# Two-layer recurrent trunk: gated linear recurrences, then chunked delta-rule state mixing

A Trainium2 kernel in Tile, and a series of changes to it. Each change is traced through the code, then its result is given.

The first layer loops over eight channel blocks with `rg_block` and `hg_block`, whose input projections run as three matmuls over high and low float32r parts, and `out_proj` with `fin0` adds the result to `x`, which is then stored in `h1d`. The second layer precomputes the first LoRA layer, the gate and the receptance into the DRAM tiles `lod`, `gd` and `rd`. It then runs 32 units, two time halves of sixteen head pairs, through the software pipeline `stage_x`, `stage_g`, `stage_a`, `stage_b`, `stage_s` and `stage_n`. TensorE accumulates in eight PSUM banks shared out by tags, VectorE and ScalarE evacuate them, GpSimd helps to combine, and DMAs move tiles through DRAM. Ordering comes from tracked tile accesses and from slots granted at first write, with a few manual edges through `after`.

## The inputs

The reference program's inputs, by name, type and shape:

~~~text
x: float32 [1, 1024, 1024]
ab_norm_g: float32 [1, 1024]
ab_w_in: float32 [1, 1024, 6144]
rg_conv_w: float32 [1, 4, 1024]
rg_conv_b: float32 [1, 1024]
rg_w_a: float32 [1, 8, 128, 128]
rg_b_a: float32 [1, 1024]
rg_w_x: float32 [1, 8, 128, 128]
rg_b_x: float32 [1, 1024]
rg_lambda: float32 [1, 1024]
hg_lb_logits: float32 [2, 1024]
hg_norm_g: float32 [1, 128]
ab_w_out: float32 [1, 2048, 1024]
c_norm_g: float32 [1, 1024]
c_mu: float32 [1, 6, 1024]
c_w_r: float32 [1, 1024, 2048]
c_w_k: float32 [1, 1024, 2048]
c_w_v: float32 [1, 1024, 2048]
c_w_g: float32 [1, 1024, 2048]
c_w0: float32 [1, 2048]
c_w1: float32 [1, 1024, 64]
c_w2: float32 [1, 64, 2048]
c_a0: float32 [1, 2048]
c_a1: float32 [1, 1024, 64]
c_a2: float32 [1, 64, 2048]
c_k_k: float32 [1, 2048]
c_k_a: float32 [1, 2048]
c_r_k: float32 [1, 32, 64]
c_lnx_g: float32 [1, 2048]
c_lnx_b: float32 [1, 2048]
c_w_o: float32 [1, 2048, 1024]
final_g: float32 [1024]
~~~

## The kernel

This version passes the check below.

~~~python
import math
from contextlib import ExitStack
import concourse.bass as bass
import concourse.tile as tile
from concourse import mybir
from concourse.masks import make_identity
from concourse._compat import with_exitstack
F32 = mybir.dt.float32
F32R = mybir.dt.float32r
U32 = mybir.dt.uint32
AF = mybir.ActivationFunctionType
ALU = mybir.AluOpType
AX = mybir.AxisListType
PSUM = bass.MemoryType.PSUM
DRAM = bass.MemoryType.DRAM
P = 128
T = 1024
D = 1024
TH = 512
NK = D // P
NCH = TH // 64
NPAIR = 16
KAPPA = math.exp(-0.5)
@with_exitstack
def trunk_kernel(ctx: ExitStack, tc: tile.TileContext, I, out, dbg=None):
    nc = tc.nc
    V, S, G, PE = nc.vector, nc.scalar, nc.gpsimd, nc.tensor
    mult, add, sub = ALU.mult, ALU.add, ALU.subtract
    cp = ctx.enter_context(tc.tile_pool(name="cp", bufs=1))
    big = ctx.enter_context(tc.tile_pool(name="big", bufs=16))
    wp = ctx.enter_context(tc.tile_pool(name="wp", bufs=3))
    pp = ctx.enter_context(tc.tile_pool(name="pp", bufs=1, space=PSUM))
    dp = ctx.enter_context(tc.tile_pool(name="dp", bufs=1, space=DRAM))
    def pg(name):
        return pp.tile([P, 512], F32, tag="g", bufs=2, name=name)
    def pm(name):
        return pp.tile([P, 512], F32, tag="m", bufs=2, name=name)
    def pq_(name):
        return pp.tile([P, 512], F32, tag="q", bufs=2, name=name)
    def ph_(name):
        return pp.tile([P, 512], F32, tag="h", bufs=1, name=name)
    def py_(name):
        return pp.tile([P, 512], F32, tag="y", bufs=1, name=name)
    def after(later, earlier):
        tc.add_manual_dep(later.ins, earlier.ins.name,
                          mybir.DependencyInfo(mybir.DependencyClass.NoSync, mybir.DependencyReason.DATA),
                          reason="order of activation tables")
    setup = ExitStack()
    tp = setup.enter_context(tc.tile_pool(name="tp", bufs=1))
    ident = cp.tile([P, P], F32, name="ident")
    make_identity(nc, ident)
    onesr = cp.tile([P, P], F32R, name="onesr")
    bdr = cp.tile([P, P], F32R, name="bdr")
    triu = cp.tile([P, P], F32, name="triu")
    rwm = cp.tile([P, P], F32, name="rwm")
    cols = cp.tile([P, 4], F32, name="cols")
    G.memset(cols[:, 0:1], 1e-6)
    G.memset(cols[:, 1:2], 64e-5)
    G.memset(cols[:, 2:3], 0.0)
    eps6, epsgn = cols[:, 0:1], cols[:, 1:2]
    sm64 = cp.tile([P, TH], F32, name="sm64")
    G.memset(sm64, 1.0)
    V.tensor_copy(onesr, sm64[:, 0:P])
    G.memset(sm64.rearrange("p (c t) -> p c t", t=64)[:, :, 0:1], 0.0)
    G.memset(triu, 1.0)
    strict = tp.tile([P, P], F32, name="strict")
    G.affine_select(out=strict, in_=triu, compare_op=ALU.is_ge, fill=0.0, base=-1,
                    pattern=[[1, P]], channel_multiplier=-1)
    G.affine_select(out=triu, in_=triu, compare_op=ALU.is_ge, fill=0.0, base=0,
                    pattern=[[1, P]], channel_multiplier=-1)
    for b in (0, 64):
        V.tensor_copy(rwm[b:b + 64, 0:64], strict[b:b + 64, b:b + 64])
        V.tensor_copy(rwm[b:b + 64, 64:128], triu[b:b + 64, b:b + 64])
    tmpc = tp.tile([P, P], F32, name="tmpc")
    G.memset(tmpc, 0.0)
    G.memset(tmpc[0:64, 0:64], 1.0)
    G.memset(tmpc[64:128, 64:128], 1.0)
    V.tensor_copy(bdr, tmpc)
    cent = cp.tile([P, P], F32, name="cent")
    V.scalar_tensor_tensor(cent, tmpc, -1.0 / 64, ident, op0=mult, op1=add)
    groups = [
        [("ab_norm_g", 8), ("rg_conv_w", 32), ("rg_conv_b", 8), ("rg_b_a", 8), ("rg_b_x", 8),
         ("rg_lambda", 8), ("hg_lb_logits", 16), ("hg_norm_g", 1)],
        [("c_norm_g", 8), ("c_mu", 48), ("c_w0", 16), ("c_a0", 16), ("c_k_k", 16)],
        [("c_k_a", 16), ("c_r_k", 16), ("c_lnx_g", 16), ("c_lnx_b", 16)],
    ]
    prm = {}
    for gi, grp in enumerate(groups):
        n = sum(r for _, r in grp)
        rows = tp.tile([P, P], F32, name=f"rows{gi}")
        r0 = 0
        for name, r in grp:
            a = I[name]
            flat = a.flatten_outer_dims() if len(a.shape) > 2 else a
            if name == "c_r_k":
                src = flat.rearrange("(r two) d -> r (two d)", two=2)
            elif name == "hg_norm_g":
                src = flat
            else:
                src = flat.rearrange("o (n p) -> (o n) p", p=P)
            nc.sync.dma_start(rows[r0:r0 + r, :], src)
            r0 += r
        ps = pm(f"prm_ps{gi}")
        PE.transpose(ps[:, :n], rows[:n, :], ident[:n, :n])
        pt = cp.tile([P, P], F32, name=f"prm{gi}")
        V.tensor_copy(pt[:, :n], ps[:, :n])
        r0 = 0
        for name, r in grp:
            prm[name] = pt[:, r0:r0 + r]
            r0 += r
    setup.close()
    lam = prm["rg_lambda"]
    small = cp.tile([P, 12, 8], F32, name="small")
    e_, y_, y2, hh, sp8, spn8, q0, q1, lb, omlb, q2, q3 = (small[:, i, :] for i in range(12))
    S.activation(e_, lam, AF.Abs)
    S.activation(e_, e_, AF.Exp, scale=-1.0)
    V.tensor_scalar(y_, e_, 2.0, None, op0=add)
    V.reciprocal(y_, y_)
    V.tensor_tensor(y_, y_, e_, op=mult)
    V.tensor_tensor(y2, y_, y_, op=mult)
    V.tensor_scalar(hh, y2, 1.0 / 17, 1.0 / 15, op0=mult, op1=add)
    for c in (13, 11, 9, 7, 5, 3, 1):
        V.tensor_tensor(hh, hh, y2, op=mult)
        V.tensor_scalar(hh, hh, 1.0 / c, None, op0=add)
    V.tensor_tensor(hh, hh, y_, op=mult)
    V.tensor_scalar(q0, lam, -1.0, 0.0, op0=mult, op1=ALU.max)
    V.scalar_tensor_tensor(q0, hh, 2.0, q0, op0=mult, op1=add)
    V.tensor_scalar(sp8, q0, 8.0, None, op0=mult)
    V.tensor_scalar(spn8, q0, -8.0, None, op0=mult)
    lg = prm["hg_lb_logits"]
    V.tensor_tensor(q1, lg[:, 0:8], lg[:, 8:16], op=ALU.max)
    V.tensor_tensor(q2, lg[:, 0:8], q1, op=sub)
    V.tensor_tensor(q3, lg[:, 8:16], q1, op=sub)
    S.activation(q2, q2, AF.Exp)
    S.activation(q3, q3, AF.Exp)
    V.tensor_tensor(q3, q3, q2, op=add)
    V.reciprocal(q3, q3)
    V.tensor_tensor(lb, q2, q3, op=mult)
    V.tensor_scalar(omlb, lb, -1.0, 1.0, op0=mult, op1=add)
    eye = cp.tile([P, 8, 32], F32, name="eye")
    G.memset(eye, 0.0)
    for g in range(4):
        for s_ in range(8):
            G.memset(eye[g * 32:(g + 1) * 32, s_, 4 * s_ + g:4 * s_ + g + 1], 1.0)
    kam1 = cp.tile([P, 16], F32, name="kam1")
    V.tensor_scalar(kam1, prm["c_k_a"], -1.0, 1.0, op0=mult, op1=add)
    y0d = dp.tile([16, P, T], F32, name="y0d")
    h1d = dp.tile([T, D], F32, name="h1d")
    u1d = dp.tile([2, P, NK, TH], F32, name="u1d")
    rd = dp.tile([2, NPAIR, P, TH], F32, name="rd")
    gd = dp.tile([2, NPAIR, P, TH], F32, name="gd")
    y1d = dp.tile([16, P, T], F32, name="y1d")
    lod = dp.tile([2, 2, P, TH], F32, name="lod")
    def load_w(src, k, c, name):
        k2 = k // 2
        v = src.rearrange("(k p) c -> p k c", p=P)
        hs, ls = [], []
        for q in range(2):
            ks = slice(q * k2, (q + 1) * k2)
            st = wp.tile([P, k2, c], F32, tag="wst", bufs=2, name=f"wst_{name}")
            nc.sync.dma_start(st, v[:, ks])
            h, l = wsplit(st, k2, c, name)
            hs += [h[:, i] for i in range(k2)]
            ls += [l[:, i] for i in range(k2)]
        return hs, ls
    def wsplit(st, k2, c, name):
        h = wp.tile([P, k2, c], F32R, tag="wH", bufs=3, name=f"wH_{name}")
        l = wp.tile([P, k2, c], F32R, tag="wL", bufs=3, name=f"wL_{name}")
        G.tensor_scalar(h, st, 1.0, None, op0=mult)
        V.tensor_tensor(l, st, h.bitcast(F32), op=sub)
        return h, l
    def xtiles(name):
        return ([big.tile([P, TH], F32R, tag="xH", name=f"{name}H{k}") for k in range(NK)],
                [big.tile([P, TH], F32R, tag="xL", name=f"{name}L{k}") for k in range(NK)])
    def gemm(ps, w, xh, xl):
        h, l = w
        for k in range(NK):
            PE.matmul(ps, h[k], xh[k], start=(k == 0), stop=False)
            PE.matmul(ps, h[k], xl[k], start=False, stop=False)
            PE.matmul(ps, l[k], xh[k], start=False, stop=(k == NK - 1))
    def rms_rstd(pool, ss, n, width, name):
        v = pool.tile([P, n], F32, tag="rs_v", bufs=2, name=f"rsv_{name}")
        r = pool.tile([P, n], F32, tag="rs_r", bufs=2, name=f"rsr_{name}")
        t = pool.tile([P, n], F32, tag="rs_t", bufs=2, name=f"rst_{name}")
        V.tensor_scalar(v, ss, 1.0 / width, 1e-6, op0=mult, op1=add)
        S.activation(r, v, AF.Sqrt)
        V.reciprocal(r, r)
        V.tensor_tensor(t, r, r, op=mult)
        V.tensor_tensor(t, t, v, op=mult)
        V.tensor_scalar(t, t, -0.5, 1.5, op0=mult, op1=add)
        V.tensor_tensor(r, r, t, op=mult)
        return r
    def split(pool, x, shape, tag, name, bufs=2):
        h = pool.tile(shape, F32R, tag=tag + "h", bufs=bufs, name=f"{name}_h")
        l = pool.tile(shape, F32R, tag=tag + "l", bufs=bufs, name=f"{name}_l")
        S.copy(h, x)
        G.tensor_tensor(l, x, h.bitcast(F32), op=sub)
        return h, l
    def out_proj(hf, yd, W, finish):
        yH, yL = [], []
        for g in range(2):
            yh, yl = xtiles("y")
            yH += yh
            yL += yl
        for q in range(16):
            st = wp.tile([P, TH], F32, tag="wst", bufs=2, name="yst")
            nc.scalar.dma_start(st, yd[q, :, hf * TH:(hf + 1) * TH])
            S.copy(yH[q], st)
            V.tensor_tensor(yL[q], st, yH[q].bitcast(F32), op=sub)
        for dq in range(4):
            acc = [pg(f"acc{i}") for i in range(2)]
            for kp in range(4):
                wh, wl = load_w(W[kp * 512:(kp + 1) * 512, dq * 256:(dq + 1) * 256], 4, 256, "o")
                for j in range(4):
                    kt = kp * 4 + j
                    for tb in range(4):
                        ts_ = slice(tb * P, (tb + 1) * P)
                        o = acc[tb // 2][:, (tb % 2) * 256:(tb % 2) * 256 + 256]
                        PE.matmul(o, yH[kt][:, ts_], wh[j], start=(kt == 0 and tb % 2 == 0), stop=False,
                                  skip_group_check=True)
                        PE.matmul(o, yH[kt][:, ts_], wl[j], start=False, stop=False, skip_group_check=True)
                        PE.matmul(o, yL[kt][:, ts_], wh[j], start=False, stop=(kt == 15), skip_group_check=True)
            for tb in range(4):
                finish(tb, slice(dq * 256, (dq + 1) * 256), acc[tb // 2][:, (tb % 2) * 256:(tb % 2) * 256 + 256])
    x2 = I["x"].flatten_outer_dims()
    uH, uL = [], []
    with tc.tile_pool(name="pre", bufs=1) as pre:
        for hf in range(2):
            ss = pre.tile([P, 4], F32, tag="ss", bufs=2, name=f"ss{hf}")
            xts = []
            for tb in range(4):
                xt = pre.tile([P, D], F32, tag="xt", bufs=6, name=f"xt{tb}")
                r0 = hf * TH + tb * P
                (nc.sync if tb % 2 else nc.scalar).dma_start(xt, x2[r0:r0 + P, :])
                jk = pre.tile([P, D], F32, tag="jk", bufs=2, name="jk")
                S.activation(jk, xt, AF.Square, accum_out=ss[:, tb:tb + 1])
                xts.append(xt)
            rstd = rms_rstd(pre, ss, 4, D, f"x{hf}")
            for tb in range(4):
                V.tensor_scalar(xts[tb], xts[tb], rstd[:, tb:tb + 1], None, op0=mult)
            uh, ul = xtiles("u")
            for k in range(NK):
                ps = pm("xT")
                for tb in range(4):
                    PE.transpose(ps[:, tb * P:(tb + 1) * P], xts[tb][:, k * P:(k + 1) * P], ident)
                gk = prm["ab_norm_g"][:, k:k + 1]
                S.activation(uh[k], ps, AF.Copy, scale=gk)
                V.scalar_tensor_tensor(ul[k], ps, gk, uh[k].bitcast(F32), op0=mult, op1=sub)
            uH.append(uh)
            uL.append(ul)
    Win = I["ab_w_in"][0]
    l0 = ctx.enter_context(ExitStack())
    w0 = l0.enter_context(tc.tile_pool(name="w0", bufs=1))
    def W0(tag, name=None, bufs=1, shape=(P, TH), dtype=F32):
        return w0.tile(list(shape), dtype, tag=tag, bufs=bufs, name=name or tag)
    sm128 = W0("sm128")
    G.memset(sm128, 1.0)
    G.memset(sm128.rearrange("p (c t) -> p c t", t=128)[:, :, 0:1], 0.0)
    scs = [W0(f"sc{i}") for i in range(2)]
    for s_ in scs:
        G.memset(s_, 0.0)
    h_prev = {}
    hg_state = {}
    def wblock(c0, name):
        return load_w(Win[:, c0:c0 + P], NK, P, name)
    def rg_block(n):
        wxa = wblock(n * P, "xa")
        wa = W0("wa", bufs=2, shape=(P, P))
        wx = W0("wx", bufs=2, shape=(P, P))
        nc.scalar.dma_start(wa, I["rg_w_a"][0, n])
        nc.scalar.dma_start(wx, I["rg_w_x"][0, n])
        cw, cb = prm["rg_conv_w"], prm["rg_conv_b"]
        xprev = None
        cg = []
        for hf in range(2):
            pxa = pg("pxa")
            gemm(pxa, wxa, uH[hf], uL[hf])
            xp = W0("xp", bufs=2, shape=(P, TH + 3))
            if hf == 0:
                G.memset(xp[:, 0:3], 0.0)
            else:
                G.tensor_scalar(xp[:, 0:3], xprev[:, TH:TH + 3], 1.0, None, op0=mult)
            S.copy(xp[:, 3:3 + TH], pxa)
            xprev = xp
            c = W0("c", bufs=2)
            V.tensor_scalar(c, xp[:, 3:3 + TH], cw[:, 24 + n:25 + n], cb[:, n:n + 1], op0=mult, op1=add)
            for j in (2, 1, 0):
                V.scalar_tensor_tensor(c, xp[:, j:j + TH], cw[:, 8 * j + n:8 * j + n + 1], c, op0=mult, op1=add)
            cg.append(c)
        hprev = None
        wga = wblock(1024 + n * P, "ga")
        for hf in range(2):
            c = cg[hf]
            pr = pm("pr")
            PE.matmul(pr, wa, c, start=True, stop=True)
            pi = pm("pi")
            PE.matmul(pi, wx, c, start=True, stop=True)
            pga = pg("pga")
            gemm(pga, wga, uH[hf], uL[hf])
            r = W0("s1", bufs=2)
            gi = W0("s2", bufs=2)
            S.activation(r, pr, AF.Sigmoid, bias=prm["rg_b_a"][:, n:n + 1])
            S.activation(gi, pi, AF.Sigmoid, bias=prm["rg_b_x"][:, n:n + 1])
            sg = W0("sg", bufs=2)
            S.activation(sg, pga, AF.Sigmoid)
            V.tensor_tensor(sg, pga, sg, op=mult)
            th = W0("th")
            S.activation(th, r, AF.Tanh, scale=sp8[:, n:n + 1])
            S.activation(r, r, AF.Exp, scale=spn8[:, n:n + 1])
            a2 = W0("a2")
            S.activation(a2, r, AF.Square)
            V.scalar_tensor_tensor(th, a2, 1.0, th, op0=add, op1=mult)
            S.activation(th, th, AF.Sqrt)
            G.tensor_tensor(c, c, gi, op=mult)
            V.tensor_tensor(c, c, th, op=mult)
            h = W0("h", bufs=2)
            V.tensor_tensor_scan(h, r, c, 0.0 if hf == 0 else hprev[:, TH - 1:TH], op0=mult, op1=add)
            hprev = h
            y = W0("y", bufs=2)
            G.tensor_tensor(y, h, sg, op=mult)
            nc.sync.dma_start(y0d[n, :, hf * TH:(hf + 1) * TH], y)
    def hg_block(n):
        lbc, omc = lb[:, n:n + 1], omlb[:, n:n + 1]
        wf = wblock(3072 + n * P, "f")
        keep = []
        for hf in range(2):
            pf = pg("pf")
            gemm(pf, wf, uH[hf], uL[hf])
            s1 = W0("s1", bufs=2)
            s2 = W0("s2", bufs=2)
            S.activation(s1, pf, AF.Sigmoid)
            S.activation(s2, pf, AF.Sigmoid, scale=-1.0)
            V.tensor_scalar(s1, s1, omc, lbc, op0=mult, op1=add)
            S.activation(s1, s1, AF.Ln)
            cum = W0("th")
            V.tensor_tensor_scan(cum, sm128, s1, 0.0, op0=mult, op1=add)
            cm = W0("cm", bufs=2)
            c4 = cum.rearrange("p (b t) -> p b t", t=P)
            V.tensor_tensor(cm.rearrange("p (b t) -> p b t", t=P), c4,
                            c4[:, :, 63:64].broadcast_to([P, 4, P]), op=sub)
            dmid = W0("dmid", bufs=2, shape=(P, 4))
            S.activation(dmid, c4[:, :, 63], AF.Exp)
            ep = W0("ep", bufs=2)
            S.activation(ep, cm, AF.Exp)
            S.activation(cm, cm, AF.Exp, scale=-1.0)
            V.scalar_tensor_tensor(cm, s2, omc, cm, op0=mult, op1=mult)
            dec = W0("dec", bufs=2, shape=(P, 4))
            V.tensor_copy(dec, ep.rearrange("p (b t) -> p b t", t=P)[:, :, P - 1])
            keep.append((cm, ep, dmid, dec))
        wq = wblock(2048 + n * P, "q")
        for hf in range(2):
            pq = pg("pq")
            gemm(pq, wq, uH[hf], uL[hf])
            ep = keep[hf][1]
            V.tensor_tensor(ep, pq, ep, op=mult)
        wv = wblock(4096 + n * P, "v")
        vts = []
        for hf in range(2):
            pv = pg("pv")
            gemm(pv, wv, uH[hf], uL[hf])
            vT = W0("vT")
            S.copy(vT, pv)
            pt = pm("vt")
            for b in range(4):
                PE.transpose(pt[:, b * P:(b + 1) * P], vT[:, b * P:(b + 1) * P], ident)
            vt = W0("vt", bufs=2)
            S.copy(vt, pt)
            vts.append(vt)
        wg = wblock(5120 + n * P, "gb")
        st = None
        for hf in range(2):
            cm, qd, dmid, dec = keep[hf]
            vt = vts[hf]
            pt = pm("kt")
            for b in range(4):
                PE.transpose(pt[:, b * P:(b + 1) * P], cm[:, b * P:(b + 1) * P], ident)
            kt = W0("kt")
            V.tensor_copy(kt, pt)
            psc = pm("psc")
            for b in range(4):
                bs = slice(b * P, (b + 1) * P)
                PE.matmul(psc[:, bs], cm[:, bs], qd[:, bs], start=True, stop=True)
            sc = scs[hf]
            V.copy_predicated(sc.rearrange("p (b t) -> p b t", t=P),
                              triu.bitcast(U32).unsqueeze(1).broadcast_to([P, 4, P]),
                              psc.rearrange("p (b t) -> p b t", t=P))
            pkv = pq_("pkv")
            for b in range(4):
                bs = slice(b * P, (b + 1) * P)
                PE.matmul(pkv[:, bs], kt[:, bs], vt[:, bs], start=True, stop=True)
            po = pq_("po")
            for b in range(4):
                bs = slice(b * P, (b + 1) * P)
                first = hf == 0 and b == 0
                sm = None
                if not first:
                    sm = W0("sm", bufs=2, shape=(P, P))
                    G.tensor_scalar(sm, st, dmid[:, b:b + 1], None, op0=mult)
                PE.matmul(po[:, bs], vt[:, bs], sc[:, bs], start=True, stop=first)
                if not first:
                    PE.matmul(po[:, bs], sm, qd[:, bs], start=False, stop=True)
                nst = W0("st", bufs=3, shape=(P, P))
                if first:
                    V.tensor_scalar(nst, pkv[:, bs], dec[:, b:b + 1], None, op0=mult)
                else:
                    V.tensor_tensor(nst, pkv[:, bs], sm, op=add)
                    V.tensor_scalar(nst, nst, dec[:, b:b + 1], None, op0=mult)
                st = nst
            pgb = pg("pgb")
            gemm(pgb, wg, uH[hf], uL[hf])
            sg = W0("sg", bufs=2)
            S.activation(sg, pgb, AF.Sigmoid)
            V.scalar_tensor_tensor(sg, pgb, prm["hg_norm_g"][:, 0:1], sg, op0=mult, op1=mult)
            sq = W0("a2")
            S.activation(sq, po, AF.Square)
            sqh, sql = split(w0, sq, [P, TH], "sq", "sq", bufs=1)
            pvr = pm("pvr")
            PE.matmul(pvr, onesr, sqh, start=True, stop=False)
            PE.matmul(pvr, onesr, sql, start=False, stop=True)
            S.activation(sq, pvr, AF.Ln, scale=1.0 / P, bias=eps6)
            S.activation(sq, sq, AF.Exp, scale=-0.5)
            V.tensor_tensor(sq, po, sq, op=mult)
            y = W0("y", bufs=2)
            G.tensor_tensor(y, sq, sg, op=mult)
            nc.sync.dma_start(y0d[8 + n, :, hf * TH:(hf + 1) * TH], y)
    for n in range(8):
        rg_block(n)
        hg_block(n)
    l0.close()
    with tc.tile_pool(name="e0", bufs=1) as e0:
        for hf in range(2):
            ht = e0.tile([P, 4, D], F32, tag="ht", bufs=1, name=f"ht{hf}")
            for tb in range(4):
                r0 = hf * TH + tb * P
                nc.scalar.dma_start(ht[:, tb, :], x2[r0:r0 + P, :])
            def fin0(tb, cs, acc):
                V.tensor_tensor(ht[:, tb, cs], acc, ht[:, tb, cs], op=add)
            out_proj(hf, y0d, I["ab_w_out"][0], fin0)
            ss = e0.tile([P, 4], F32, tag="ss", bufs=2, name=f"ss1{hf}")
            for tb in range(4):
                r0 = hf * TH + tb * P
                nc.sync.dma_start(h1d[r0:r0 + P, :], ht[:, tb, :])
                jk = e0.tile([P, D], F32, tag="jk", bufs=2, name="jk")
                S.activation(jk, ht[:, tb, :], AF.Square, accum_out=ss[:, tb:tb + 1])
            rstd = rms_rstd(e0, ss, 4, D, f"h{hf}")
            hs = []
            for tb in range(4):
                hh_ = e0.tile([P, D], F32, tag="hs", bufs=4, name=f"hs{tb}")
                V.tensor_scalar(hh_, ht[:, tb, :], rstd[:, tb:tb + 1], None, op0=mult)
                hs.append(hh_)
            for k in range(NK):
                ps = pm("hT")
                for tb in range(4):
                    PE.transpose(ps[:, tb * P:(tb + 1) * P], hs[tb][:, k * P:(k + 1) * P], ident)
                uk = e0.tile([P, TH], F32, tag="uk", bufs=3, name="uk")
                S.activation(uk, ps, AF.Copy, scale=prm["c_norm_g"][:, k:k + 1])
                nc.sync.dma_start(u1d[hf, :, k, :], uk)
    if dbg is not None and "h1" in dbg:
        nc.sync.dma_start(dbg["h1"], h1d)
        return
    sper = cp.tile([P, NPAIR, 64], F32, name="sper")
    def shifted(pool, hf, k, tu="u", td="dl"):
        u = pool.tile([P, TH + 1], F32, tag=tu, bufs=2 if tu == "u" else 1, name="u")
        nc.sync.dma_start(u[:, 1:], u1d[hf, :, k, :])
        if hf == 0:
            G.memset(u[:, 0:1], 0.0)
        else:
            nc.sync.dma_start(u[:, 0:1], u1d[0, :, k, TH - 1:TH])
        dl = pool.tile([P, TH], F32, tag=td, bufs=1, name="dl")
        G.tensor_tensor(dl, u[:, 0:TH], u[:, 1:TH + 1], op=sub)
        return u[:, 1:TH + 1], dl
    def mix(x, u, dl, i, k, xh, xl):
        V.scalar_tensor_tensor(x, dl, prm["c_mu"][:, i * 8 + k:i * 8 + k + 1], u, op0=mult, op1=add)
        S.copy(xh, x)
        G.tensor_tensor(xl, x, xh.bitcast(F32), op=sub)
    with tc.tile_pool(name="gr", bufs=1) as gr:
        ws = []
        for w1 in ("c_w1", "c_a1"):
            hs, ls = [], []
            v = I[w1][0].rearrange("(k p) c -> p k c", p=P)
            for q in range(2):
                st = wp.tile([P, 4, P], F32, tag="wst", bufs=2, name="l1st")
                for d in range(2):
                    nc.sync.dma_start(st[:, :, d * 64:(d + 1) * 64], v[:, q * 4:q * 4 + 4])
                h = gr.tile([P, 4, P], F32R, name=f"{w1}h{q}")
                l = gr.tile([P, 4, P], F32R, name=f"{w1}l{q}")
                S.copy(h, st)
                V.tensor_tensor(l, st, h.bitcast(F32), op=sub)
                hs += [h[:, i] for i in range(4)]
                ls += [l[:, i] for i in range(4)]
            ws.append((hs, ls))
        for hf in range(2):
            pss = [pm("lora"), pm("lora")]
            for k in range(NK):
                u, dl = shifted(gr, hf, k)
                for j, i in ((0, 1), (1, 4)):
                    xh = gr.tile([P, TH], F32R, tag="lxh", bufs=2, name="lxh")
                    xl = gr.tile([P, TH], F32R, tag="lxl", bufs=2, name="lxl")
                    mix(gr.tile([P, TH], F32, tag="xm", bufs=2, name="xm"), u, dl, i, k, xh, xl)
                    h, l = ws[j]
                    PE.matmul(pss[j], h[k], xh, start=(k == 0), stop=False)
                    PE.matmul(pss[j], h[k], xl, start=False, stop=False)
                    PE.matmul(pss[j], l[k], xh, start=False, stop=(k == NK - 1))
            for j, act in ((0, AF.Tanh), (1, AF.Copy)):
                f = gr.tile([P, TH], F32, tag="lf", bufs=2, name="lf")
                S.activation(f, pss[j], act)
                nc.sync.dma_start(lod[hf, j], f)
        for i, nm, W in ((5, "g", I["c_w_g"][0]), (0, "r", I["c_w_r"][0])):
            xs = []
            for hf in range(2):
                xh, xl = xtiles(nm)
                for k in range(NK):
                    u, dl = shifted(gr, hf, k)
                    x = gr.tile([P, TH], F32, tag="xm", bufs=2, name="xm")
                    mix(x, u, dl, i, k, xh[k], xl[k])
                xs.append((xh, xl))
            for p in range(NPAIR):
                w = load_w(W[:, p * P:(p + 1) * P], NK, P, nm)
                for hf in range(2):
                    ps = pg("gr")
                    gemm(ps, w, *xs[hf])
                    o = gr.tile([P, TH], F32, tag="gro", bufs=3, name="gro")
                    if nm == "g":
                        S.activation(o, ps, AF.Sigmoid)
                        V.tensor_tensor(o, ps, o, op=mult)
                        nc.scalar.dma_start(gd[hf, p], o)
                    else:
                        S.copy(o, ps)
                        nc.scalar.dma_start(rd[hf, p], o)
    hr = (slice(0, 64), slice(64, 128))
    ur = (slice(64, 128), slice(0, 64))
    identr = cp.tile([P, P], F32R, name="identr")
    V.tensor_copy(identr, ident)
    id2r = cp.tile([P, 64], F32R, name="id2r")
    for h in range(2):
        V.tensor_copy(id2r[hr[h]], ident[hr[h], hr[h]])
    cw0n = cp.tile([P, 16], F32, name="cw0n")
    ca0n = cp.tile([P, 16], F32, name="ca0n")
    V.tensor_scalar(cw0n, prm["c_w0"], -1.0, None, op0=mult)
    V.tensor_scalar(ca0n, prm["c_a0"], -1.0, None, op0=mult)
    u1 = ctx.enter_context(ExitStack())
    w1p = u1.enter_context(tc.tile_pool(name="w1", bufs=1))
    def W1(tag, bufs=1, shape=(P, TH), dtype=F32, name=None):
        return w1p.tile(list(shape), dtype, tag=tag, bufs=bufs, name=name or tag)
    def ch(t, w=64):
        return t.rearrange("p (c t) -> p c t", t=w)
    xkv = {}
    lor = {}
    def stage_x(hf):
        xk, xv = xtiles("xk"), xtiles("xv")
        for k in range(NK):
            u, dl = shifted(w1p, hf, k, "lam", "sig")
            mix(W1("ysq", name="xm"), u, dl, 2, k, xk[0][k], xk[1][k])
            mix(W1("gt", name="xm"), u, dl, 3, k, xv[0][k], xv[1][k])
        fl = W1("lorl", dtype=F32R)
        res = []
        for j in range(2):
            f = W1("k", name="lf")
            nc.sync.dma_start(f, lod[hf, j])
            fh = W1(f"lorh{j}", dtype=F32R)
            S.copy(fh, f)
            V.tensor_tensor(fl[hr[j]], f[hr[j]], fh[hr[j]].bitcast(F32), op=sub)
            res.append(fh)
        lor[hf] = (res[0], res[1], fl)
        xkv[hf] = (xk, xv)
    def lora2(w2, p, hf, j):
        st = W1("l2st", shape=(P, P))
        for q in range(2):
            nc.scalar.dma_start(st[q * 64:(q + 1) * 64, :], w2[:, p * P:(p + 1) * P])
        hl = W1("l2hl", shape=(P, P), dtype=F32R)
        G.tensor_scalar(hl, st, 1.0, None, op0=mult)
        h2 = W1("l2h", shape=(P, P), dtype=F32R)
        G.tensor_scalar(h2[0:64], hl[0:64].bitcast(F32), 1.0, None, op0=mult)
        G.tensor_tensor(h2[64:128], st[64:128], hl[64:128].bitcast(F32), op=sub)
        ps = pm("lora2")
        PE.matmul(ps, h2, lor[hf][j], start=True, stop=False)
        PE.matmul(ps, hl[hr[j]], lor[hf][2][hr[j]], start=False, stop=True)
        return ps
    def sigmoid(o, ps, nbias):
        S.activation(o, ps, AF.Exp, scale=-1.0, bias=nbias)
        S.activation(o, o, AF.Ln, bias=1.0)
        S.activation(o, o, AF.Exp, scale=-1.0)
    def stage_g(u):
        hf, p = u["hf"], u["p"]
        cs = slice(p * P, (p + 1) * P)
        wk = load_w(I["c_w_k"][0][:, cs], NK, P, "k")
        pk = pg("pk")
        gemm(pk, wk, *xkv[hf][0])
        u["kr"] = W1("kr", bufs=2)
        S.copy(u["kr"], pk)
        wv = load_w(I["c_w_v"][0][:, cs], NK, P, "v")
        pv = pg("pv")
        gemm(pv, wv, *xkv[hf][1])
        u["vT"] = W1("vT", bufs=2)
        S.copy(u["vT"], pv)
    def halves(tag, bufs, shape):
        return [W1(tag, bufs=bufs, shape=shape) for _ in range(2)]
    def stage_a(u):
        hf, p = u["hf"], u["p"]
        pv1 = slice(p, p + 1)
        kr, vT = u["kr"], u["vT"]
        rt = W1("r")
        nc.scalar.dma_start(rt, rd[hf, p])
        bv = W1("bv", bufs=3)
        psw = lora2(I["c_w2"][0], p, hf, 0)
        sig = W1("sig")
        sigmoid(sig, psw, cw0n[:, pv1])
        psa = lora2(I["c_a2"][0], p, hf, 1)
        a = W1("a")
        sigmoid(a, psa, ca0n[:, pv1])
        V.tensor_tensor_scan(sig, sm64, sig, 0.0, op0=mult, op1=add)
        lamt = W1("lam", shape=(P, NCH, 65))
        G.memset(lamt[:, :, 0:1], 1.0)
        S.activation(lamt[:, :, 1:65], ch(sig), AF.Exp, scale=-KAPPA)
        lc = W1("lc", bufs=3, shape=(P, NCH))
        G.tensor_scalar(lc, lamt[:, :, 64], 1.0, None, op0=mult)
        li = sig
        S.activation(li, sig, AF.Exp, scale=KAPPA)
        k = W1("k")
        S.activation(k, a, AF.Identity, scale=prm["c_k_a"][:, pv1], bias=kam1[:, pv1])
        V.tensor_tensor(k, kr, k, op=mult)
        sq = bv
        S.activation(sq, kr, AF.Square, scale=prm["c_k_k"][:, pv1])
        sqh, sql = split2(sq, "sq")
        pn = pm("pn")
        PE.matmul(pn, bdr, sqh, start=True, stop=False)
        PE.matmul(pn, bdr, sql, start=False, stop=True)
        V.tensor_scalar(sq, pn, 1e-24, None, op0=ALU.max)
        S.activation(sq, sq, AF.Ln)
        S.activation(sq, sq, AF.Exp, scale=-0.5)
        kk = kr
        V.scalar_tensor_tensor(kk, kr, prm["c_k_k"][:, pv1], sq, op0=mult, op1=mult)
        pt = W1("P", bufs=2, shape=(P, NCH, P))
        bk = W1("BK", shape=(P, NCH, P))
        V.scalar_tensor_tensor(pt[:, :, 0:64], ch(kk), -1.0, lamt[:, :, 0:64], op0=mult, op1=mult)
        V.tensor_tensor(pt[:, :, 64:128], ch(rt), lamt[:, :, 1:65], op=mult)
        G.tensor_tensor(kk, kk, a, op=mult)
        for h in range(2):
            G.tensor_tensor(bk[hr[h], :, h * 64:h * 64 + 64], ch(k)[hr[h]], ch(li)[hr[h]], op=mult)
            V.tensor_tensor(bk[hr[h], :, 64 - h * 64:128 - h * 64], ch(kk)[hr[h]], ch(li)[hr[h]], op=mult)
        am = halves("am", 5, (P, 2, 4, P))
        nd = dp.tile([2, 2, NCH, 32, 32], F32, tag="nd", bufs=2, name="nd")
        for q in range(2):
            for h in range(2):
                pa = pm("pa")
                for c in range(4):
                    PE.matmul(pa[:, c * P:(c + 1) * P], bk[hr[h], q * 4 + c, :], pt[hr[h], q * 4 + c, :],
                              start=True, stop=True)
                V.tensor_tensor(am[q][:, h], pa.rearrange("p (c t) -> p c t", t=P),
                                rwm.unsqueeze(1).broadcast_to([P, 4, P]), op=mult)
                for b in range(2):
                    r0 = ur[h].start + b * 32
                    nc.sync.dma_start(nd[h, b, q * 4:q * 4 + 4].rearrange("c m t -> m c t"),
                                      am[q][r0:r0 + 32, h, :, b * 32:(b + 1) * 32])
        nb = W1("nb", shape=(P, 32, 32))
        for g in range(4):
            nc.sync.dma_start(nb[g * 32:(g + 1) * 32], nd.rearrange("h b c m t -> (h b c) m t"))
        pat = pm("pat")
        for c in range(NCH):
            for h in range(2):
                PE.matmul(pat[ur[h], c * 64:(c + 1) * 64], pt[hr[h], c, 0:64], ident[hr[h], hr[h]],
                          start=True, stop=True, tile_position=(hr[h].start, ur[h].start))
        atm = W1("atm", bufs=2, shape=(P, NCH, 64))
        S.copy(atm.rearrange("p c k -> p (c k)"), pat)
        bkt = W1("bkt", bufs=2, shape=(P, 2, NCH, 64))
        for h in range(2):
            pbt = pm("pbt")
            for c in range(NCH):
                PE.transpose(pbt[:, c * 64:(c + 1) * 64], bk[hr[h], c, :], ident[hr[h], hr[h]])
            S.copy(bkt[:, h].rearrange("p c d -> p (c d)"), pbt)
        V.scalar_tensor_tensor(rt, rt, prm["c_r_k"][:, pv1], k, op0=mult, op1=mult)
        bh, bl = split2(rt, "sq")
        pb = pm("pb")
        PE.matmul(pb, bdr, bh, start=True, stop=False)
        PE.matmul(pb, bdr, bl, start=False, stop=True)
        V.tensor_tensor(bv, pb, vT, op=mult)
        uv = halves("uv", 5, (P, 2, 4, 64))
        pvt = pm("pvt")
        for c in range(NCH):
            for h in range(2):
                PE.matmul(pvt[hr[h], c * 64:(c + 1) * 64], vT[hr[h], c * 64:(c + 1) * 64], cent[hr[h], hr[h]],
                          start=True, stop=True, tile_position=(h * 64, h * 64))
        for q in range(2):
            for h in range(2):
                S.copy(uv[q][hr[h], h], pvt[hr[h], q * 256:(q + 1) * 256].rearrange("p (c v) -> p c v", v=64))
        pr0 = pm("pr0")
        for c in range(NCH):
            for h in range(2):
                PE.matmul(pr0[ur[h], c * 64:(c + 1) * 64], am[c // 4][hr[h], h, c % 4, 0:64],
                          uv[c // 4][hr[h], h, c % 4, :], start=True, stop=True,
                          tile_position=(hr[h].start, ur[h].start))
        rs = W1("rs", bufs=2, shape=(P, NCH, 64))
        S.copy(rs.rearrange("p c v -> p (c v)"), pr0)
        u.update(pt=pt, am=am, bkt=bkt, atm=atm, uv=uv, bv=bv, nb=nb, lc=lc, rs=rs)
    def split2(x, tag):
        h = W1(tag + "h", dtype=F32R)
        l = W1(tag + "l", dtype=F32R)
        S.copy(h, x)
        G.tensor_tensor(l, x, h.bitcast(F32), op=sub)
        return h, l
    def stage_b(u):
        am, nb = u["am"], u["nb"]
        xd = dp.tile([2, 2, NCH, 32, 32], F32, tag="xd", bufs=2, name="xd")
        xi = W1("xi", shape=(P, 8, 32))
        G.tensor_scalar(xi, eye, 1.0, None, op0=mult)
        tmp = W1("itmp", shape=(P, 256))
        for m in range(0, 31):
            w = 31 - m
            n = m // 4 + 1
            t3 = tmp[:, 0:n * w].rearrange("p (i t) -> p i t", t=w)
            V.tensor_tensor(t3, xi[:, 0:n, m:m + 1].broadcast_to([P, n, w]),
                            nb[:, m:m + 1, m + 1:32].broadcast_to([P, n, w]), op=mult)
            V.tensor_tensor(xi[:, 0:n, m + 1:32], xi[:, 0:n, m + 1:32], t3, op=add)
        xt = W1("xt", shape=(P, NCH, 64))
        x1 = W1("x1", shape=(P, NCH, 32))
        for g in range(4):
            nc.sync.dma_start(xd.rearrange("h b c (s g) t -> g (h b c) s t", g=4)[g], xi[g * 32:(g + 1) * 32])
        for h in range(2):
            r0 = ur[h].start
            G.memset(xt[r0 + 32:r0 + 64, :, 0:32], 0.0)
            for b in range(2):
                nc.sync.dma_start(xt[r0 + b * 32:r0 + (b + 1) * 32, :, b * 32:(b + 1) * 32],
                                  xd[h, b].rearrange("c m t -> m c t"))
            V.transpose(x1[r0:r0 + 32].rearrange("p c t -> p (c t)"), xt[r0:r0 + 32, :, 0:32])
        pl = pq_("pl")
        for c in range(NCH):
            for h in range(2):
                r0 = ur[h].start
                ra, rb = slice(r0, r0 + 32), slice(r0 + 32, r0 + 64)
                PE.matmul(pl[rb, c * 32:c * 32 + 32], am[c // 4][ra, h, c % 4, 32:64], x1[ra, c, :],
                          start=True, stop=True, tile_position=(r0, r0 + 32))
        for h in range(2):
            rb = slice(ur[h].start + 32, ur[h].start + 64)
            S.copy(x1[rb].rearrange("p c t -> p (c t)"), pl[rb, 0:256])
        pl2 = pq_("pl2")
        for c in range(NCH):
            for h in range(2):
                r0 = ur[h].start
                ra, rb = slice(r0, r0 + 32), slice(r0 + 32, r0 + 64)
                PE.matmul(pl2[ra, c * 32:c * 32 + 32], x1[rb, c, :], xt[rb, c, 32:64], start=True, stop=True,
                          tile_position=(r0 + 32, r0))
        for h in range(2):
            ra = slice(ur[h].start, ur[h].start + 32)
            S.copy(xt[ra, :, 32:64], pl2[ra, 0:256].rearrange("p (c t) -> p c t", t=32))
        u["xt"] = xt
    def stage_s(u):
        hf, p = u["hf"], u["p"]
        xt, lc, pt, am, bkt, atm, uv, rs = (u[n_] for n_ in ("xt", "lc", "pt", "am", "bkt", "atm", "uv", "rs"))
        def cs(c):
            return slice(c * 64, c * 64 + 64)
        p1 = pq_("p1")
        for c in range(NCH):
            for h in range(2):
                PE.matmul(p1[ur[h], cs(c)], xt[ur[h], c, :], atm[ur[h], c, :], start=True, stop=True,
                          tile_position=(ur[h].start, ur[h].start))
        t1 = W1("t1", shape=(P, NCH, 64))
        S.copy(t1.rearrange("p c k -> p (c k)"), p1)
        p0 = pq_("p0")
        for c in range(NCH):
            for h in range(2):
                PE.matmul(p0[ur[h], cs(c)], xt[ur[h], c, :], rs[ur[h], c, :], start=True, stop=True,
                          tile_position=(ur[h].start, ur[h].start))
        for q in range(2):
            V.tensor_copy(uv[q][ur[0], 0], p0[ur[0], q * 256:(q + 1) * 256].rearrange("p (c v) -> p c v", v=64))
            S.copy(uv[q][ur[1], 1], p0[ur[1], q * 256:(q + 1) * 256].rearrange("p (c v) -> p c v", v=64))
        p2 = pq_("p2")
        mi = PE.matmul(p2, identr, id2r.unsqueeze(1).broadcast_to([P, NCH, 64]), start=True, stop=False,
                       skip_group_check=True)
        for c in range(NCH):
            for h in range(2):
                m_ = PE.matmul(p2[hr[h], cs(c)], t1[ur[h], c, :], bkt[ur[h], h, c, :], start=False, stop=True,
                               tile_position=(ur[h].start, hr[h].start), skip_group_check=True)
                after(m_, mi)
        gm = W1("gm", shape=(P, NCH, 64))
        S.copy(gm.rearrange("p c k -> p (c k)"), p2)
        p3 = pq_("p3")
        for c in range(NCH):
            for h in range(2):
                PE.matmul(p3[hr[h], cs(c)], t1[ur[h], c, :], am[c // 4][ur[h], h, c % 4, 64:128], start=True,
                          stop=True, tile_position=(ur[h].start, hr[h].start))
        rp = W1("rp", shape=(P, NCH, 64))
        V.tensor_tensor(rp, p3.rearrange("p (c t) -> p c t", t=64), pt[:, :, 64:128], op=add)
        ph = ph_("ph")
        f = [None, None]
        for c in range(NCH):
            for h in range(2):
                m_ = PE.matmul(ph[hr[h], cs(c)], bkt[:, h, c, :], uv[c // 4][:, h, c % 4, :], start=(c == 0),
                               stop=False, skip_group_check=True)
                if c == 0:
                    f[h] = m_
                else:
                    after(m_, f[h])
        sts = W1("sts", shape=(P, NCH, 64))
        st = None if hf == 0 else sper[:, p, :]
        sl = []
        for c in range(NCH):
            sl.append(st)
            last = c == NCH - 1
            if last and hf == 1:
                break
            if st is not None:
                for h in range(2):
                    PE.matmul(ph[hr[h], cs(c)], gm[hr[h], c, :], st[hr[h], :], start=False, stop=True,
                              tile_position=(hr[h].start, hr[h].start), skip_group_check=True)
            nst = sper[:, p, :] if last else sts[:, c, :]
            V.tensor_scalar(nst, ph[:, cs(c)], lc[:, c:c + 1], None, op0=mult)
            st = nst
        py = py_("py")
        f = [None, None]
        for c in range(NCH):
            for h in range(2):
                m_ = PE.matmul(py[hr[h], cs(c)], uv[c // 4][:, h, c % 4, :], am[c // 4][:, h, c % 4, 64:128],
                               start=(c == 0), stop=False, skip_group_check=True)
                if c == 0:
                    f[h] = m_
                else:
                    after(m_, f[h])
        for c in range(NCH):
            if sl[c] is not None:
                for h in range(2):
                    PE.matmul(py[hr[h], cs(c)], sl[c][hr[h], :], rp[hr[h], c, :], start=False, stop=True,
                              tile_position=(hr[h].start, hr[h].start), skip_group_check=True)
        u["py"] = py
    def stage_n(u):
        hf, p = u["hf"], u["p"]
        pv1 = slice(p, p + 1)
        py = u["py"]
        gt = W1("gt")
        nc.scalar.dma_start(gt, gd[hf, p])
        ysq = W1("ysq")
        S.activation(ysq, py, AF.Square)
        yh, yl = split2(ysq, "sq")
        pvr = pq_("pvr")
        PE.matmul(pvr, bdr, yh, start=True, stop=False)
        PE.matmul(pvr, bdr, yl, start=False, stop=True)
        S.activation(ysq, pvr, AF.Ln, scale=1.0 / 64, bias=epsgn)
        S.activation(ysq, ysq, AF.Exp, scale=-0.5)
        V.tensor_tensor(ysq, py, ysq, op=mult)
        V.scalar_tensor_tensor(ysq, ysq, prm["c_lnx_g"][:, pv1], u["bv"], op0=mult, op1=add)
        V.scalar_tensor_tensor(gt, ysq, prm["c_lnx_b"][:, pv1], gt, op0=add, op1=mult)
        nc.sync.dma_start(y1d[p, :, hf * TH:(hf + 1) * TH], gt)
    S.preload_act_table_set("natural_log_exp_and_others")
    units = [dict(hf=hf, p=p) for hf in range(2) for p in range(NPAIR)]
    n = len(units)
    for s in range(-3, n + 1):
        if 0 <= s - 1:
            stage_n(units[s - 1])
        if 0 <= s < n:
            stage_s(units[s])
        if 0 <= s + 1 < n:
            stage_b(units[s + 1])
        if 0 <= s + 2 < n:
            stage_a(units[s + 2])
        if s + 3 < n:
            if units[s + 3]["p"] == 0:
                stage_x(units[s + 3]["hf"])
            stage_g(units[s + 3])
    u1.close()
    with tc.tile_pool(name="fp", bufs=1) as fp:
        fgb = fp.tile([P, D], F32, name="fgb")
        nc.sync.dma_start(fgb, I["final_g"].rearrange("(o d) -> o d", o=1).broadcast_to([P, D]))
        for hf in range(2):
            ht = fp.tile([P, 4, D], F32, tag="hf", bufs=2, name="hf")
            nc.scalar.dma_start(ht, h1d[hf * TH:(hf + 1) * TH, :].rearrange("(b p) d -> p b d", p=P))
            def fin1(tb, c_, acc):
                V.tensor_tensor(ht[:, tb, c_], acc, ht[:, tb, c_], op=add)
            out_proj(hf, y1d, I["c_w_o"][0], fin1)
            ss = fp.tile([P, 4], F32, tag="ssf", bufs=2, name="ssf")
            for tb in range(4):
                jk = fp.tile([P, D], F32, tag="jk", bufs=2, name="jkf")
                S.activation(jk, ht[:, tb, :], AF.Square, accum_out=ss[:, tb:tb + 1])
            rstd = rms_rstd(fp, ss, 4, D, f"f{hf}")
            for tb in range(4):
                V.scalar_tensor_tensor(ht[:, tb, :], ht[:, tb, :], rstd[:, tb:tb + 1], fgb, op0=mult, op1=mult)
                r0 = hf * TH + tb * P
                nc.sync.dma_start(out[0, r0:r0 + P, :], ht[:, tb, :])
_INS = ["x", "ab_norm_g", "ab_w_in", "rg_conv_w", "rg_conv_b", "rg_w_a", "rg_b_a", "rg_w_x", "rg_b_x",
        "rg_lambda", "hg_lb_logits", "hg_norm_g", "ab_w_out", "c_norm_g", "c_mu", "c_w_r", "c_w_k", "c_w_v",
        "c_w_g", "c_w0", "c_w1", "c_w2", "c_a0", "c_a1", "c_a2", "c_k_k", "c_k_a", "c_r_k", "c_lnx_g",
        "c_lnx_b", "c_w_o", "final_g"]
_OUTS = [((1, 1024, 1024), "float32")]
def kernel(**inputs):
    import numpy as _np
    import concourse.bacc as _bacc
    import concourse.tile as _tile
    from concourse import mybir as _mybir
    from concourse.bass_utils import run_bass_kernel_spmd as _run
    nc = _bacc.Bacc("TRN2", target_bir_lowering=False, num_devices=1)
    arrays, args = {}, {}
    for name in _INS:
        a = _np.ascontiguousarray(inputs[name])
        arrays[f"in_{name}_dram"] = a
        args[name] = nc.dram_tensor(f"in_{name}_dram", a.shape, _mybir.dt.from_np(a.dtype), kind="ExternalInput").ap()
    shape, dtype = _OUTS[0]
    o = nc.dram_tensor("out_0_dram", shape, _mybir.dt.from_np(_np.dtype(dtype)), kind="ExternalOutput").ap()
    with _tile.TileContext(nc) as tc:
        trunk_kernel(tc, args, o)
    r = _run(nc, [arrays], core_ids=[0])
    return r.results[0]["out_0_dram"]
~~~

## The check

Each version is built for the chip and then run in the instruction-level simulator with its race detector on. The run must end, and the outputs must be finite and agree with the reference within bounds. A version can fail by a data race (a PSUM bank conflict among them), a semaphore race, a deadlock, NaN or inf, wrong values, a read of memory that it has not written, or a refusal by the build. The simulator fills memory that was never written with NaN and refuses most reads of bytes that still belong to an earlier tile. Tile gives a tile its slot at its first write; tiles of one tag take their slots in the order in which the code first writes them, while other ready work may be reordered; a deadlock over slots is found when the kernel is built.

## Change 1, to the kernel above

~~~diff
--- before.py
+++ after.py
@@ -35,8 +35,10 @@
         return pp.tile([P, 512], F32, tag="g", bufs=2, name=name)
     def pm(name):
         return pp.tile([P, 512], F32, tag="m", bufs=2, name=name)
+    def pe_(name):
+        return pp.tile([P, 512], F32, tag="e", bufs=1, name=name)
     def pq_(name):
-        return pp.tile([P, 512], F32, tag="q", bufs=2, name=name)
+        return pp.tile([P, 512], F32, tag="q", bufs=1, name=name)
     def ph_(name):
         return pp.tile([P, 512], F32, tag="h", bufs=1, name=name)
     def py_(name):
@@ -388,7 +390,7 @@
             for b in range(4):
                 bs = slice(b * P, (b + 1) * P)
                 PE.matmul(pkv[:, bs], kt[:, bs], vt[:, bs], start=True, stop=True)
-            po = pq_("po")
+            po = pe_("po")
             for b in range(4):
                 bs = slice(b * P, (b + 1) * P)
                 first = hf == 0 and b == 0
@@ -521,7 +523,7 @@
                     gemm(ps, w, *xs[hf])
                     o = gr.tile([P, TH], F32, tag="gro", bufs=3, name="gro")
                     if nm == "g":
-                        S.activation(o, ps, AF.Sigmoid)
+                        lact = S.activation(o, ps, AF.Sigmoid)
                         V.tensor_tensor(o, ps, o, op=mult)
                         nc.scalar.dma_start(gd[hf, p], o)
                     else:
@@ -572,12 +574,15 @@
         h2 = W1("l2h", shape=(P, P), dtype=F32R)
         G.tensor_scalar(h2[0:64], hl[0:64].bitcast(F32), 1.0, None, op0=mult)
         G.tensor_tensor(h2[64:128], st[64:128], hl[64:128].bitcast(F32), op=sub)
-        ps = pm("lora2")
+        ps = pe_("lora2")
         PE.matmul(ps, h2, lor[hf][j], start=True, stop=False)
         PE.matmul(ps, hl[hr[j]], lor[hf][2][hr[j]], start=False, stop=True)
         return ps
+    tabs = S.preload_act_table_set("natural_log_exp_and_others")
+    after(tabs, lact)
     def sigmoid(o, ps, nbias):
-        S.activation(o, ps, AF.Exp, scale=-1.0, bias=nbias)
+        e_ = S.activation(o, ps, AF.Exp, scale=-1.0, bias=nbias)
+        after(e_, tabs)
         S.activation(o, o, AF.Ln, bias=1.0)
         S.activation(o, o, AF.Exp, scale=-1.0)
     def stage_g(u):
@@ -622,7 +627,7 @@
         sq = bv
         S.activation(sq, kr, AF.Square, scale=prm["c_k_k"][:, pv1])
         sqh, sql = split2(sq, "sq")
-        pn = pm("pn")
+        pn = pe_("pn")
         PE.matmul(pn, bdr, sqh, start=True, stop=False)
         PE.matmul(pn, bdr, sql, start=False, stop=True)
         V.tensor_scalar(sq, pn, 1e-24, None, op0=ALU.max)
@@ -638,6 +643,21 @@
         for h in range(2):
             G.tensor_tensor(bk[hr[h], :, h * 64:h * 64 + 64], ch(k)[hr[h]], ch(li)[hr[h]], op=mult)
             V.tensor_tensor(bk[hr[h], :, 64 - h * 64:128 - h * 64], ch(kk)[hr[h]], ch(li)[hr[h]], op=mult)
+        V.scalar_tensor_tensor(rt, rt, prm["c_r_k"][:, pv1], k, op0=mult, op1=mult)
+        bh, bl = split2(rt, "sq")
+        pb = pe_("pb")
+        PE.matmul(pb, bdr, bh, start=True, stop=False)
+        PE.matmul(pb, bdr, bl, start=False, stop=True)
+        V.tensor_tensor(bv, pb, vT, op=mult)
+        uv = halves("uv", 5, (P, 2, 4, 64))
+        pvt = pm("pvt")
+        for c in range(NCH):
+            for h in range(2):
+                PE.matmul(pvt[hr[h], c * 64:(c + 1) * 64], vT[hr[h], c * 64:(c + 1) * 64], cent[hr[h], hr[h]],
+                          start=True, stop=True, tile_position=(h * 64, h * 64))
+        for q in range(2):
+            for h in range(2):
+                S.copy(uv[q][hr[h], h], pvt[hr[h], q * 256:(q + 1) * 256].rearrange("p (c v) -> p c v", v=64))
         am = halves("am", 5, (P, 2, 4, P))
         nd = dp.tile([2, 2, NCH, 32, 32], F32, tag="nd", bufs=2, name="nd")
         for q in range(2):
@@ -839,7 +859,6 @@
         V.scalar_tensor_tensor(ysq, ysq, prm["c_lnx_g"][:, pv1], u["bv"], op0=mult, op1=add)
         V.scalar_tensor_tensor(gt, ysq, prm["c_lnx_b"][:, pv1], gt, op0=add, op1=mult)
         nc.sync.dma_start(y1d[p, :, hf * TH:(hf + 1) * TH], gt)
-    S.preload_act_table_set("natural_log_exp_and_others")
     units = [dict(hf=hf, p=p) for hf in range(2) for p in range(NPAIR)]
     n = len(units)
     for s in range(-3, n + 1):
@@ -893,7 +912,7 @@
         args[name] = nc.dram_tensor(f"in_{name}_dram", a.shape, _mybir.dt.from_np(a.dtype), kind="ExternalInput").ap()
     shape, dtype = _OUTS[0]
     o = nc.dram_tensor("out_0_dram", shape, _mybir.dt.from_np(_np.dtype(dtype)), kind="ExternalOutput").ap()
-    with _tile.TileContext(nc) as tc:
+    with _tile.TileContext(nc, schedule_with_timeline_sim=True) as tc:
         trunk_kernel(tc, args, o)
     r = _run(nc, [arrays], core_ids=[0])
     return r.results[0]["out_0_dram"]
~~~

The change adds a PSUM tag `e`, cuts tag `q` to one buffer, orders the activation-table preload explicitly, turns on `schedule_with_timeline_sim`, and inserts a `pb`/`bv`/`uv` block earlier in `stage_a`. Two things are to be checked: whether the five `uv` slots cover every tile `halves` makes for the units in flight, and whether `rt` carries exactly one factor of `c_r_k` and `k` when `bv` is last written.

`halves("uv", 5, (P, 2, 4, 64))` now stands twice in `stage_a`, so each unit makes four tiles of tag `uv` over five slots. The first pair is only written, by `S.copy(uv[q][hr[h], h], ...)`, because the second call rebinds `uv`; `pr0` and `stage_s` use the second pair. A unit's second pair is last read in its `stage_s`, which the main loop traces before `stage_a` of the unit two later. When a pair is requested, only the previous unit's two tiles must stay live, and two plus two fit in five.

`rt` is loaded from `rd`, and `pt[:, :, 64:128]` takes it unscaled. The inserted `V.scalar_tensor_tensor(rt, rt, prm["c_r_k"][:, pv1], k, op0=mult, op1=mult)` multiplies it in place by `c_r_k` and `k`. The original line, after the `bkt` copies, is still there and multiplies by both again; nothing between rewrites `rt` or `k`.

The second `split2(rt, "sq")` therefore feeds r·(c_r_k·k)² into `pb = pm("pb")`, and the second `V.tensor_tensor(bv, pb, vT, op=mult)` overwrites the correct `bv`. `stage_n` adds `u["bv"]` for every unit, so `y1d`, and through `out_proj` all of `out`, carries a wrong bonus term.

Verdict: it gives wrong values.

Result: the version gave wrong values.

~~~text
output 0 (1, 1024, 1024): relative error 1.209e+00 (under 2e-2 is asked for); farthest at (0, 216, 876): -26.671703338623047 for 35.85175704956055
~~~

## Change 2, to the kernel above

~~~diff
--- before.py
+++ after.py
@@ -35,8 +35,10 @@
         return pp.tile([P, 512], F32, tag="g", bufs=2, name=name)
     def pm(name):
         return pp.tile([P, 512], F32, tag="m", bufs=2, name=name)
+    def pe_(name):
+        return pp.tile([P, 512], F32, tag="e", bufs=1, name=name)
     def pq_(name):
-        return pp.tile([P, 512], F32, tag="q", bufs=2, name=name)
+        return pp.tile([P, 512], F32, tag="q", bufs=1, name=name)
     def ph_(name):
         return pp.tile([P, 512], F32, tag="h", bufs=1, name=name)
     def py_(name):
@@ -388,7 +390,7 @@
             for b in range(4):
                 bs = slice(b * P, (b + 1) * P)
                 PE.matmul(pkv[:, bs], kt[:, bs], vt[:, bs], start=True, stop=True)
-            po = pq_("po")
+            po = pe_("po")
             for b in range(4):
                 bs = slice(b * P, (b + 1) * P)
                 first = hf == 0 and b == 0
@@ -521,7 +523,7 @@
                     gemm(ps, w, *xs[hf])
                     o = gr.tile([P, TH], F32, tag="gro", bufs=3, name="gro")
                     if nm == "g":
-                        S.activation(o, ps, AF.Sigmoid)
+                        lact = S.activation(o, ps, AF.Sigmoid)
                         V.tensor_tensor(o, ps, o, op=mult)
                         nc.scalar.dma_start(gd[hf, p], o)
                     else:
@@ -572,12 +574,15 @@
         h2 = W1("l2h", shape=(P, P), dtype=F32R)
         G.tensor_scalar(h2[0:64], hl[0:64].bitcast(F32), 1.0, None, op0=mult)
         G.tensor_tensor(h2[64:128], st[64:128], hl[64:128].bitcast(F32), op=sub)
-        ps = pm("lora2")
+        ps = pe_("lora2")
         PE.matmul(ps, h2, lor[hf][j], start=True, stop=False)
         PE.matmul(ps, hl[hr[j]], lor[hf][2][hr[j]], start=False, stop=True)
         return ps
+    tabs = S.preload_act_table_set("natural_log_exp_and_others")
+    after(tabs, lact)
     def sigmoid(o, ps, nbias):
-        S.activation(o, ps, AF.Exp, scale=-1.0, bias=nbias)
+        e_ = S.activation(o, ps, AF.Exp, scale=-1.0, bias=nbias)
+        after(e_, tabs)
         S.activation(o, o, AF.Ln, bias=1.0)
         S.activation(o, o, AF.Exp, scale=-1.0)
     def stage_g(u):
@@ -622,7 +627,7 @@
         sq = bv
         S.activation(sq, kr, AF.Square, scale=prm["c_k_k"][:, pv1])
         sqh, sql = split2(sq, "sq")
-        pn = pm("pn")
+        pn = pe_("pn")
         PE.matmul(pn, bdr, sqh, start=True, stop=False)
         PE.matmul(pn, bdr, sql, start=False, stop=True)
         V.tensor_scalar(sq, pn, 1e-24, None, op0=ALU.max)
@@ -638,6 +643,21 @@
         for h in range(2):
             G.tensor_tensor(bk[hr[h], :, h * 64:h * 64 + 64], ch(k)[hr[h]], ch(li)[hr[h]], op=mult)
             V.tensor_tensor(bk[hr[h], :, 64 - h * 64:128 - h * 64], ch(kk)[hr[h]], ch(li)[hr[h]], op=mult)
+        V.scalar_tensor_tensor(rt, rt, prm["c_r_k"][:, pv1], k, op0=mult, op1=mult)
+        bh, bl = split2(rt, "sq")
+        pb = pe_("pb")
+        PE.matmul(pb, bdr, bh, start=True, stop=False)
+        PE.matmul(pb, bdr, bl, start=False, stop=True)
+        V.tensor_tensor(bv, pb, vT, op=mult)
+        uv = halves("uv", 5, (P, 2, 4, 64))
+        pvt = pm("pvt")
+        for c in range(NCH):
+            for h in range(2):
+                PE.matmul(pvt[hr[h], c * 64:(c + 1) * 64], vT[hr[h], c * 64:(c + 1) * 64], cent[hr[h], hr[h]],
+                          start=True, stop=True, tile_position=(h * 64, h * 64))
+        for q in range(2):
+            for h in range(2):
+                S.copy(uv[q][hr[h], h], pvt[hr[h], q * 256:(q + 1) * 256].rearrange("p (c v) -> p c v", v=64))
         am = halves("am", 5, (P, 2, 4, P))
         nd = dp.tile([2, 2, NCH, 32, 32], F32, tag="nd", bufs=2, name="nd")
         for q in range(2):
@@ -668,21 +688,6 @@
             for c in range(NCH):
                 PE.transpose(pbt[:, c * 64:(c + 1) * 64], bk[hr[h], c, :], ident[hr[h], hr[h]])
             S.copy(bkt[:, h].rearrange("p c d -> p (c d)"), pbt)
-        V.scalar_tensor_tensor(rt, rt, prm["c_r_k"][:, pv1], k, op0=mult, op1=mult)
-        bh, bl = split2(rt, "sq")
-        pb = pm("pb")
-        PE.matmul(pb, bdr, bh, start=True, stop=False)
-        PE.matmul(pb, bdr, bl, start=False, stop=True)
-        V.tensor_tensor(bv, pb, vT, op=mult)
-        uv = halves("uv", 5, (P, 2, 4, 64))
-        pvt = pm("pvt")
-        for c in range(NCH):
-            for h in range(2):
-                PE.matmul(pvt[hr[h], c * 64:(c + 1) * 64], vT[hr[h], c * 64:(c + 1) * 64], cent[hr[h], hr[h]],
-                          start=True, stop=True, tile_position=(h * 64, h * 64))
-        for q in range(2):
-            for h in range(2):
-                S.copy(uv[q][hr[h], h], pvt[hr[h], q * 256:(q + 1) * 256].rearrange("p (c v) -> p c v", v=64))
         pr0 = pm("pr0")
         for c in range(NCH):
             for h in range(2):
@@ -839,7 +844,6 @@
         V.scalar_tensor_tensor(ysq, ysq, prm["c_lnx_g"][:, pv1], u["bv"], op0=mult, op1=add)
         V.scalar_tensor_tensor(gt, ysq, prm["c_lnx_b"][:, pv1], gt, op0=add, op1=mult)
         nc.sync.dma_start(y1d[p, :, hf * TH:(hf + 1) * TH], gt)
-    S.preload_act_table_set("natural_log_exp_and_others")
     units = [dict(hf=hf, p=p) for hf in range(2) for p in range(NPAIR)]
     n = len(units)
     for s in range(-3, n + 1):
@@ -893,7 +897,7 @@
         args[name] = nc.dram_tensor(f"in_{name}_dram", a.shape, _mybir.dt.from_np(a.dtype), kind="ExternalInput").ap()
     shape, dtype = _OUTS[0]
     o = nc.dram_tensor("out_0_dram", shape, _mybir.dt.from_np(_np.dtype(dtype)), kind="ExternalOutput").ap()
-    with _tile.TileContext(nc) as tc:
+    with _tile.TileContext(nc, schedule_with_timeline_sim=True) as tc:
         trunk_kernel(tc, args, o)
     r = _run(nc, [arrays], core_ids=[0])
     return r.results[0]["out_0_dram"]
~~~

The change moves the `pb`/`bv`/`uv` block earlier in `stage_a`, adds a one-buffer PSUM tag `e`, cuts `q` to one buffer, orders the table preload explicitly, and enables `schedule_with_timeline_sim`. Two things are to be checked: whether each `e` and `q` tile is released without waiting on a later tile of its tag, and whether `pt` takes `rt` before `rt` is rescaled in place.

PSUM tags are `g` 2, `m` 2, `e` 1, `q` 1, `h` 1 and `y` 1, which is eight banks of 2 KiB. In `hg_block`, `pkv` and `po` overlap, but `pkv` is in `q` and `po` in `e`. `pkv` is last read by the `nst` line of `b` = 3, and `po` by `V.tensor_tensor(sq, po, sq, op=mult)`, which needs `pvr` of tag `m`.

In `stage_a` tag `e` serves `psw`, `psa`, `pn`, `pb`; each is evacuated, by `sigmoid`'s first Exp, that Exp again, the `1e-24` maximum and the `bv` product, before the next one's first matmul. Tag `q` serves `pl`, `pl2`, `p1`, `p0`, `p2`, `p3` and `stage_n`'s `pvr`, each likewise read out before the next. Every slot's release lies earlier in the code than the next request, so no circle can close.

`V.tensor_tensor(pt[:, :, 64:128], ch(rt), lamt[:, :, 1:65], op=mult)` precedes the moved block, and the tracked write-after-read keeps that order. `rt` is rescaled once. `sq`, an alias of `bv`, is last read by the `kk` product above. `pr0` still follows both `am` and `uv`.

Verdict: it passes the check.

Result: the version passed the check.

## Change 3, on top of change 2

~~~diff
--- before.py
+++ after.py
@@ -578,11 +578,8 @@
         PE.matmul(ps, h2, lor[hf][j], start=True, stop=False)
         PE.matmul(ps, hl[hr[j]], lor[hf][2][hr[j]], start=False, stop=True)
         return ps
-    tabs = S.preload_act_table_set("natural_log_exp_and_others")
-    after(tabs, lact)
     def sigmoid(o, ps, nbias):
-        e_ = S.activation(o, ps, AF.Exp, scale=-1.0, bias=nbias)
-        after(e_, tabs)
+        S.activation(o, ps, AF.Exp, scale=-1.0, bias=nbias)
         S.activation(o, o, AF.Ln, bias=1.0)
         S.activation(o, o, AF.Exp, scale=-1.0)
     def stage_g(u):
~~~

The change deletes the explicit preload `tabs` and the two `after` edges that tied it to `lact` and to the first Exp in `sigmoid`. Two things are to be checked: whether each Exp and Ln from `stage_a` onward still runs with a loaded table set that contains it, and whether the first Exp in `sigmoid` has its `ps` and `o` ordering from data dependencies alone.

After the change no line calls `preload_act_table_set`. In the unit stages ScalarE runs Exp, Ln, Square, Identity and copies, and after them `rms_rstd` runs Sqrt. The first layer already mixes sets without a preload line: `rg_block` uses Sigmoid, Tanh, Exp and Sqrt, and `hg_block` Sigmoid, Ln and Exp. The Trainium skill's page "ScalarE: Activation LUTs" states that the back end places a load before every activation that needs one. The deleted line chose which set was loaded, and when; each Exp and Ln still finds its function.

`S.activation(o, ps, AF.Exp, scale=-1.0, bias=nbias)` reads `ps`, which the two matmuls of `lora2` write, and `cw0n` or `ca0n`, written earlier by VectorE. These are tracked reads after writes. `o` is `sig` or `a`, one slot each: their previous holders end in the `bk` products, in `G.tensor_tensor(kk, kk, a, op=mult)`, or for `sig` also in `mix` of `stage_x`, all earlier in the code.

The Ln and second Exp follow through `o` itself. The removed edges were `NoSync` and carried no data. `psw` is read before `psa` takes the one slot of `e`, so the slots still turn over in code order.

Verdict: it passes the check.

Result: the version passed the check.
